# A change to a kernel

A Trainium2 kernel in raw Bass. Each change is traced through the code before it is run; then its result is given, and at the end why.

## The inputs

From the reference program:

~~~python
D_MODEL = 1024
BATCH = 1
SEQ = 512
DEPTH = 1
N_META = 16
BLOCK_Q = 128
EPS = 1e-6
NEG_INF = -1e30
SSM_WIDTH = D_MODEL // 2
SSM_GROUP = 16
SSM_GROUPS = SSM_WIDTH // SSM_GROUP
SSM_STATE = 64
DT_MIN = 1e-3
DT_MAX = 1e-1
ATT_HEADS = 4
QK_DIM = 64
V_DIM = 2 * QK_DIM
ATT_WIDTH = ATT_HEADS * V_DIM
QK_COLS = ATT_HEADS * 2 * QK_DIM
IN_COLS = SSM_WIDTH + 2 * QK_COLS + ATT_WIDTH + 2 * D_MODEL
SPLITS = (SSM_WIDTH,
          SSM_WIDTH + QK_COLS,
          SSM_WIDTH + 2 * QK_COLS,
          SSM_WIDTH + 2 * QK_COLS + ATT_WIDTH,
          SSM_WIDTH + 2 * QK_COLS + ATT_WIDTH + D_MODEL)
D_FF = ((8 * D_MODEL // 3 + 127) // 128) * 128
CONV_W = 3
DEPTH_2 = 2
CHUNK = 64
D_MIX = D_MODEL
GROUP_W = D_MIX // 4
NORM_EPS = 1e-6
MASK_VALUE = -1e30
GATE_FLOOR = 1e-20
A_KERNEL = 31
B_HEADS = 4
B_DK = GROUP_W // B_HEADS
B_DV = GROUP_W // B_HEADS
C_HEADS = 4
C_HEADDIM = GROUP_W // C_HEADS
C_GROUPS = 2
C_STATE = 128
C_CONV = 4
D_HEADS = 4
D_Q_RANK = 256
def setup_inputs(seed=0):
    out = dict(first_inputs(seed))
    for name, value in second_inputs(seed + 1).items():
        if name != "x":
            out[name + "_2"] = value
    return out
def setup_inputs(seed=0):
    import zlib
    import numpy as np
    out = dict(_drawn_inputs(seed))
    spreads = {}
    factors = {'ssm_a_re': 8.0,
     'ssm_a_im': 2.803,
     'ssm_log_dt': 2.808,
     'ssm_b_re': 3.942,
     'ssm_b_im': 3.935,
     'ssm_c_re': 3.981,
     'ssm_c_im': 3.941,
     'ssm_glu_b': 8.0,
     'q_norm_g': 4.218,
     'k_norm_g': 4.335,
     'subln_g': 3.981,
     'conv_b': 6.959,
     'post_norm_g_2': 3.042,
     'a_dw_b_2': 4.817,
     'a_ln_g_2': 8.0,
     'a_ln_b_2': 8.0,
     'a_pw_b_2': 5.95,
     'b_norm_g_2': 6.365,
     'c_norm_g_2': 3.848,
     'd_qa_g_2': 8.0,
     'd_kva_g_2': 8.0}
    for name, (base, spread) in spreads.items():
        noise = np.random.default_rng([zlib.crc32(name.encode()), seed]).standard_normal(out[name].shape)
        drawn = base * np.exp(spread * noise) if base else spread * noise
        out[name] = jnp.asarray(drawn.astype(out[name].dtype))
    for name, factor in factors.items():
        out[name] = (out[name] * factor).astype(out[name].dtype)
    return out
~~~

## The kernel

This version passes the check below. Parts that the changes do not touch are left out, as marked.

~~~python
from contextlib import ExitStack
import numpy as np
import concourse.bass as bass
from concourse import mybir
F32 = mybir.dt.float32
I32 = mybir.dt.int32
ACT = mybir.ActivationFunctionType
ALU = mybir.AluOpType
AX = mybir.AxisListType
P = 128
D = 1024
KD = D // P
# ... lines 13 to 20 left out
LAYERS = 2
NPROJ = 28
# ... lines 23 to 59 left out
NSW = 2048
# ... lines 61 to 64 left out
    order = [(0, x) for x in (0, 3, 1, 2, 4, 5, 6)] + [(1, x) for x in range(7)]
# ... lines 66 to 76 left out
READ = numbered([(i, x) for i in (0, 1) for x in (1, 2, 4, 5, 6)] + [(i, x) for i in (2, 3) for x in (1, 2, 5, 6)]
                + [(2, 4), (3, 4)] + [(i, x) for i in range(4, LAST) for x in (1, 2, 4, 5, 6) if (i, x) != EARLY] + [(LAST, x) for x in (1, 2, 5, 6, 4)])
# ... lines 79 to 83 left out
MIXED = (6, 8, 10, 12, 14, 16, 18, 20)
LATE = (22, 24, 26)
LATE_DST = {6: 8, 8: 0, 10: 2, 12: 4, 14: 10, 16: 12, 18: 14, 20: 20, 22: 26, 24: 24, 26: 22}
PAIRS = MIXED + LATE + (NPROJ, NPROJ + 2)
PRODUCTS = (0, 1, 2, 3, 5, 4, 6)
USE = {j: PRODUCTS for j in PAIRS}
# ... lines 90 to 95 left out
def place_of(j, x):
    return divmod(USE[j].index(x), 2)
def layer_loads():
    loads = []
    for j in range(NPROJ + KD):
        if j in PAIRS:
            loads += [(j, y) for y in range(4)]
        elif j - 1 not in PAIRS:
# ... lines 104 to 108 left out
NSUMS = LAYERS * (8 * len(PAIRS) + 2)
# ... lines 110 to 122 left out
    def __call__(self, name, add=1):
# ... lines 124 to 127 left out
def build(nc, a, out):
    with ExitStack() as ctx:
        def sb(name, shape, dt=F32):
            return ctx.enter_context(nc.sbuf_tensor(name, shape, dt))
        SEMS = {}
# ... lines 133 to 150 left out
        for name in ("par_in", "cst_in", "sc_far", "g_p", "ones_in", "eps_ready", "v_zero", "v_ready", "v_part", "o_turned", "v_fold", "s5_dt", "ys_gelu",
# ... lines 152 to 154 left out
                     "o_root", "o_norm", "glu_th", "ys_ready", "mix_ready", "h_ready", "ffc", "ffg", "small_in",
                     "b_tok", "a_sq", "gate_th", "c_th", "c_x", "c_acb", "c_cme", "d_root", "d_qe", "d_trig", "d_q",
                     "d_sc", "d_ex", "d_wt", "y_sq", "pos_in", "a_act", "a_dve", "a_mul", "b_act", "b_dve", "b_mul",
                     "b_zero", "c_act", "c_dve", "c_mul", "c_tok", "d_misc", "d_key", "d_mul", "d_tok", "d_tr", "g_used",
                     "par2_in", "w2_free", "x1_ready", "x2", "y_done", "dt_ready", "sq_sum", "y_sum", "sa_ready", "tb_ready", "snap", "ff_p", "ff_u", "n_read", "g_snap", "g_read", "g_c", "w_sums",
                     "late_copied", "late_added"):
            sem(name)
        ring = sb("ring", [P, WSLOTS, 1024])
        X = sb("X", [P, KD, T])
        HN = sb("HN", [P, KD, T])
        R = sb("R", [P, T])
        PJ = sb("PJ", [P, NPROJ, T])
        V = sb("V", [P, 5, 512])
        par1 = sb("params1", [P, NV1])
        cst = sb("consts", [P, NCC])
        SC = sb("SC", [P, NSC])
        def c(name, lo=0, n=None, rows=P):
            s, e = CC[name]
            return cst[0:rows, s + lo:e if n is None else s + lo + n]
# ... lines 174 to 271 left out
        SW = V[:].rearrange("p a b -> p (a b)")[:, 0:NSW]
        PAR2 = V[:].rearrange("p a b -> p (a b)")[:, NSW:NSW + LAYERS * NV2].rearrange("p (l c) -> p l c", l=LAYERS)
        def v2(l, name, k=0, m=1, rows=P):
            s_ = V2[name][0] + k
            return PAR2[0:rows, l, s_:s_ + m]
# ... lines 277 to 286 left out
        BS = SC[:, at[0]:at[0] + 2048].rearrange("p (h x q) -> p h x q", h=2, x=8)
# ... lines 288 to 341 left out
        LAYER0 = a["wst"].shape[0] - LAYERS * (NPROJ + KD)
        def ring_at(l, j, y=0):
            return (LAYER0 + NLOADS * l + LOAD_AT[j, y]) % WSLOTS
        def weight_blocks(l, j):
            w0, w1 = (a["wst"][LAYER0 + (NPROJ + KD) * l + j + x] for x in range(2))
            return w0[:, 0:512], w0[:, 512:1024], w1[:, 0:512], w1[:, 512:1024]
        def sum_block(l, j, x):
            y, z = place_of(j, x)
            return a["wsum"][l, PAIRS.index(j), y, :, 512 * z:512 * z + 512]
        def load_source(l, j, y):
            slot_ = a["wst"][LAYER0 + (NPROJ + KD) * l + j]
            if j not in PAIRS or USE[j][2 * y:2 * y + 2] == (0, 1):
                return slot_
            if y == 3:
                return weight_blocks(l, j)[3]
            return a["wsum"][l, PAIRS.index(j), y]
        def pair_block(l, j, x):
            y, z = place_of(j, x)
# ... lines 360 to 372 left out
        def _(sp):
# ... lines 374 to 378 left out
            def load(k, src=None):
                if k >= WSLOTS:
                    sp.wait_ge(*n(f"w_free{k % WSLOTS}"))
                src = w[k] if src is None else src
                sp.dma_start(ring[:, k % WSLOTS, 0:src.shape[1]], src).then_inc(SEMS[f"w_ready{k % WSLOTS}"], 16)
# ... lines 384 to 401 left out
            for l in range(LAYERS):
                for k, (j, y) in enumerate(LOADS):
                    if (j, y) == (PAIRS[0], 1):
                        sp.wait_ge(SEMS["w_sums"], 16 * (NSUMS // LAYERS) * (l + 1))
# ... lines 406 to 416 left out
            for h, q in enumerate(HE):
                for k0, k1 in EG[h]:
                    stored += 1
                    sp.wait_ge(SEMS["x2"], (LAYERS - 1) * 2 * KD + stored)
                    sp.dma_start(out[k0:k1, :, q].rearrange("a p c -> p a c"), XK[:, k0:k1, q]).then_inc(SEMS["out_done"], 16)
            sp.wait_ge(SEMS["out_done"], 16 * stored)
            sp.wait_ge(SEMS["x_again"], 16 * KD * (2 * LAYERS + 1))
        @block.tensor
        def _(pe):
# ... lines 426 to 453 left out
            for _ in range(3):
# ... lines 455 to 498 left out
            def warm(n_):
                for _ in range(n_):
# ... lines 501 to 703 left out
            pe.wait_ge(*n("o_norm"))
# ... lines 705 to 711 left out
            for i in range(2):
                for k in range(WSLOTS):
                    s = (2 + k) % 4
                    slot(s)
                    for x in range(2):
                        p = 2 * (k % 2) + x
                        put(p)
                        for h, q in enumerate(HQ):
                            for b in range(4):
                                src = PJ[:, (8 + b) if x == 0 else (4 + b), q]
                                if i == 0 and k == 0 and x == 1 and h == 0:
                                    pe.wait_ge(*n("o_turned"))
                                ins = mm(PS[p][:, h, 0:257], ring[:, s, (4 * x + b) * P:(4 * x + b) * P + P], src,
# ... lines 725 to 747 left out
            def product(i, x):
# ... lines 749 to 753 left out
                lo, hi = ([rows[:, r:r + 4, q] for q in half] for r in (0, 4))
                right = (lo[0], hi[0], TB[:, 1], TB[:, 0], hi[1], TB[:, 2], TB[:, 3])[x]
# ... lines 756 to 809 left out
            def down(g, xs):
# ... lines 811 to 821 left out
                for m in sorted({m for m, _ in steps}):
# ... lines 823 to 852 left out
            for l in range(LAYERS):
                def part(j, lo=0, hi=KD):
                    r, b = ring_at(l, j), in_bank(l, j)
                    if lo == 0:
                        slot(r)
                        take(b)
                    for i in range(lo, hi):
# ... lines 860 to 864 left out
                    if hi == KD:
# ... lines 866 to 869 left out
                def late(j, *products):
                    right = (HN[:, 0:4, HF[0]], HN[:, 4:8, HF[0]], SIDE[:, 1], SIDE[:, 0], HN[:, 4:8, HF[1]], SIDE[:, 2], SIDE[:, 3])
                    for x in products:
                        b = late_bank(l, j, x)
                        y, z = place_of(j, x)
                        if z == 0:
                            slot(ring_at(l, j, y))
                        if (j, x) == (PAIRS[0], 2):
# ... lines 878 to 892 left out
                def d_query(h):
                    x = (6, 7, 2, 3)[h]
                    take(x)
                    for b in range(2):
                        w0 = SWQ + (2 * h + b) * P
                        ins = mm(bank(x), SW[:, w0:w0 + P], CQ[:, b, :], start=(b == 0), stop=(b == 1))
                    ins.then_inc(SEMS[f"ba{x}"], 1)
                def d_keys(g):
                    for x in range(2):
                        take(4 + 2 * g + x)
                    for x in range(2):
                        b, hk = 4 + 2 * g + x, SWK + (2 * g + x) * 64
                        mm(bank(b)[64 * x:64 * x + 64], SW[:, hk:hk + 64], CK, start=True, stop=True).then_inc(SEMS[f"ba{b}"], 1)
                def d_values():
                    for x in range(2):
                        take(2 + x)
                        for t in (2 * x, 2 * x + 1):
                            ins = mm(bank(2 + x)[:, (t % 2) * 256:(t % 2) * 256 + 256], CK[:, t * P:t * P + P], SW[:, SWV:SWV + 256],
# ... lines 911 to 987 left out
                def b_out():
# ... lines 989 to 991 left out
                    for e in range(2):
                        pair = [(cc, (cc + e) % 2, slice(64 * ((cc + e) % 2), 64 * ((cc + e) % 2) + 64)) for cc in range(2)]
                        for t in range(4):
                            for cc, hh, rows in pair:
                                v0 = cc * P + 64 * hh
                                ins = mm(bank(6 + cc)[rows, t * P:t * P + P], VT[:, t, v0:v0 + 64], BS[:, hh, 4 * cc + t, :],
# ... lines 998 to 1022 left out
                def a_mix():
                    pe.wait_ge(*n("a_mul"))
                    for m in range(2):
                        take(6 + m)
                        for b in range(2):
                            o = SWP + (2 * m + b) * P
                            ins = mm(bank(6 + m), SW[:, o:o + P], CA[:, b, :], start=(b == 0), stop=(b == 1))
# ... lines 1030 to 1044 left out
                def c_turn(src, b0, who):
                    for x in range(2):
                        take(b0 + x)
                        for y in range(4):
                            t, cc = 2 * x + y // 2, y % 2
                            ins = nc.tensor.transpose(bank(b0 + x)[:, y * P:y * P + P], PJ2[:, src + cc, t * P:t * P + P], c("ident"))
# ... lines 1051 to 1091 left out
                def head(l, j, h, lo=0, hi=KD, first=False):
                    r = ring_at(l, j)
                    if lo == 0:
# ... lines 1095 to 1097 left out
                    for x in range(lo, hi):
# ... lines 1099 to 1103 left out
                    if hi == KD:
# ... lines 1105 to 1134 left out
                pe.wait_ge(*n("small_in", 16))
# ... lines 1136 to 1224 left out
                def out_pair(g, x):
                    j = NPROJ + 2 * g
                    right = (YLO[:, :, HF[0]], YHI[:, :, HF[0]], OSIDE[:, 1], OSIDE[:, 0], YHI[:, :, HF[1]], OSIDE[:, 2], OSIDE[:, 3])[x]
                    y, z = place_of(j, x)
# ... lines 1229 to 1245 left out
                HT = HF if l + 1 < LAYERS else HE
                def tail(i, h, lo=0, hi=KD):
                    r = ring_at(l, NPROJ + i)
                    q = HT[h]
                    if lo == 0:
# ... lines 1251 to 1253 left out
                    for x, src in enumerate((24, 25, 26, 27, 20, 21, 22, 23)):
                        if not lo <= x < hi:
                            continue
                        ins = mm(bank(out_bank(l, i))[:, 0:q.stop - q.start], ring[:, r, x * P:x * P + P], PJ2[:, src, q],
# ... lines 1258 to 1260 left out
                    if hi == KD:
# ... lines 1262 to 1288 left out
                if l + 1 < LAYERS:
                    pre_sum(0)
                tail(7, 1, 4, KD)
                if l + 1 < LAYERS:
# ... lines 1293 to 1303 left out
        def _(act):
# ... lines 1305 to 1314 left out
            def norm(src, ready, nb=2, width=H):
                log_exp()
                for k in range(KD):
                    ready(k)
                    af(HN[:, k, 0:nb * width], src[:, k, :], ACT.Square).then_inc(SEMS["sq_ready"], 1)
# ... lines 1320 to 1490 left out
            for _ in range(2):
# ... lines 1492 to 1545 left out
            def gelu():
                act.wait_ge(*n("ffc"))
                af(GL[:, :], CV[:, :], ACT.Gelu_apprx_tanh).then_inc(SEMS["ffg"], 1)
# ... lines 1549 to 1597 left out
            for l in range(LAYERS):
# ... lines 1599 to 1656 left out
                def b_rect(i):
                    m = 1 << i
                    act.wait_ge(SEMS["b_zero"], 1)
                    full(6)
                    full(7)
                    for b in range(P // (2 * m)):
                        r0 = 2 * m * b
                        ins = af(BS[r0:r0 + m, :, :, r0 + m:r0 + 2 * m],
# ... lines 1665 to 1843 left out
                for x in range(2):
                    rows = slice(64 * x, 64 * x + 64)
                    full(4 + x)
                    for cc in range(2):
                        src = slice(64 * ((x + cc) % 2), 64 * ((x + cc) % 2) + 64)
                        ins = af(RB[rows, cc, :], bank(4 + x)[src], ACT.Ln, bias=epsc[rows, 0:1], scale=1.0 / 64)
# ... lines 1850 to 1884 left out
                def out_square(i):
                    act.wait_ge(*n("late_added"))
                    af(PJ2[:, i, :], HNY[:, i, :], ACT.Square).then_inc(SEMS["y_sq"], 1)
                    if l + 1 == LAYERS:
                        af(HNY[:, i, :], HNY[:, i, :], ACT.Copy, scale=v2(l, "post", i))
                def evac_y(i, q):
                    b = out_bank(l, i)
                    full(b)
                    w = q.stop - q.start
                    af(PJ2[:, i, q], bank(b)[:, 0:w], ACT.Square).then_inc(SEMS["y_sq"], 1)
                    released(af(HNY[:, i, q], bank(b)[:, 0:w], ACT.Copy, scale=1.0 if l + 1 < LAYERS else v2(l, "post", i)), b)
                def half_root(b, q):
                    full(b)
                    released(af(R[:, q], bank(b)[:, 0:q.stop - q.start], ACT.Ln, bias=epsc[:, 0:1], scale=1.0 / D), b)
                    step(act.drain())
                    af(R[:, q], R[:, q], ACT.Exp, scale=-0.5).then_inc(SEMS["rms_root"], 1)
                def squares(k0, q):
                    for k in range(k0, k0 + 4):
                        act.wait_ge(*n("x2"))
                        af(HN[:, k, q], XK[:, k, q], ACT.Square).then_inc(SEMS["sq_ready"], 1)
                more = l + 1 < LAYERS
                HT = HF if more else HE
                for g, x in OUT_ORDER:
                    out_copied(g, x)
                    if (g, x) == (0, 0):
                        late_gate(26, HF[0])
                    if (g, x) == (0, 3):
                        log_exp()
                    if (g, x) in ((1, 1), (1, 2)):
                        out_square(x - 1)
                out_square(2)
                out_square(3)
                for i in range(4, KD):
                    evac_y(i, HT[0])
                half_root(2, HT[0])
                evac_y(4, HT[1])
                if more:
                    squares(0, HF[0])
                evac_y(5, HT[1])
                if more:
                    squares(4, HF[0])
                evac_y(6, HT[1])
                if more:
                    half_root(3, HF[0])
                evac_y(7, HT[1])
                half_root(2, HT[1])
                if more:
                    head(l + 1, 0, HF[0])
                    squares(0, HF[1])
                    head(l + 1, 1, HF[0])
                    squares(4, HF[1])
                    head(l + 1, 2, HF[0])
                    half_root(3, HF[1])
                    head(l + 1, 3, HF[0])
        @block.gpsimd
        def _(pool):
            n = Tally("pool", pool, SEMS)
            tt = nc.gpsimd.tensor_tensor
            def step(ins):
                ins.then_inc(SEMS["pool_step"], 1)
                pool.wait_ge(*n("pool_step"))
            nc.gpsimd.memset(SS[:, :, :, 0:1], 0.0)
            nc.gpsimd.memset(TOEP[:, :, :], 0.0).then_inc(SEMS["toep_z"], 1)
            pool.wait_ge(*n("trig"))
            pool.wait_ge(*n("dk"))
            pool.wait_ge(*n("cc"))
            nc.gpsimd.memset(DK.rearrange("p a (i n) -> p (a i) n", i=4)[:, :, 0:1], 0.0)
            def outer(dst, r, s, a):
                x = (CO, SI)[r][:, a::4, 17:28].unsqueeze(3).broadcast_to([P, 4, S5A, S5B])
                y = (CO, SI)[s][:, a::4, 5:17].unsqueeze(2).broadcast_to([P, 4, S5A, S5B])
                return tt(dst.rearrange("p (i b j) -> p i b j", i=4, b=S5A), x, y, ALU.mult)
            for a_ in range(4):
                if a_ == 3:
                    pool.wait_ge(*n("s5_ph_free"))
                pr, pi = PHASES[a_]
                outer(pr, 0, 0, a_)
                outer(PT[:, 0, :], 1, 1, a_)
                outer(pi, 0, 1, a_)
                step(outer(PT[:, 1, :], 1, 0, a_))
                tt(pr, pr, PT[:, 0, :], ALU.subtract)
                step(tt(pi, pi, PT[:, 1, :], ALU.add))
                pool.sem_inc(SEMS["s5_ph"], 1)
                if a_ == 2:
                    pool.wait_ge(*n("toep_k"))
                    for s_ in range(4):
                        rows = slice(32 * s_, 32 * s_ + 32)
                        o = TOEP[rows, :, 96 - 32 * s_:P - 32 * s_]
                        ins = tt(o, o, RAW[rows, 4, :, :], ALU.add)
# ... lines 1973 to 2005 stand in the diff
                    pool.wait_ge(*n("w2_free"))
                    pool.dma_start(SW[:, :], a["small"][l + 1]).then_inc(SEMS["small_in"], 16)
        @block.vector
        def _(dve):
            n = Tally("dve", dve, SEMS)
            v = nc.vector
            tt, stt, ts = v.tensor_tensor, v.scalar_tensor_tensor, v.tensor_scalar
            def link(ins):
                ins.then_inc(SEMS["dve_step"], 1)
                dve.wait_ge(*n("dve_step"))
            def mark(name):
                dve.drain().then_inc(SEMS[name], 1)
            def post(name):
                dve.sem_inc(SEMS[name], 1)
            def join():
                link(dve.drain())
            v.memset(XS.rearrange("p a r n -> p (a r n)")[:, 0:512], 1.0)
            v.memset(epsc[:, 0:1], EPS)
            v.memset(epsc[:, 1:2], 1e-5)
            v.memset(epsc[:, 2:3], 1.0)
            v.memset(junk[:, :], 0.0).then_inc(SEMS["eps_ready"], 1)
            for p in range(4):
                dve.sem_inc(SEMS[f"free{p}"], 1)
            dve.wait_ge(SEMS["par_in"], 16)
            dt, ard, th, t5, th4, th16, th48, fr, nfi, w = (s5c[:, k, :] for k in range(10))
            are, aim = (par1[:, V1[k][0]:V1[k][1]] for k in ("are", "aim"))
            LR, LI = LRI[:, 0], LRI[:, 1]
            lam0 = V1["lam"][0]
            lamv = par1[:, lam0:lam0 + 256].rearrange("p (a b c) -> p a b c", a=2, b=2)
            link(tt(T2[:, 0, 0:128].rearrange("p (a c) -> p a c", a=2), lamv[:, :, 0, :], lamv[:, :, 1, :], ALU.mult))
            v.tensor_reduce(lamc[:, 0:2], T2[:, 0, 0:128].rearrange("p (a c) -> p a c", a=2), AX.X, ALU.add)
            ts(lamc[:, 5:6], v1("qg"), 0.125, None, ALU.mult)
            ts(lamc[:, 6:7], v1("subg"), 1.0 - LAM_INIT, None, ALU.mult)
            ts(glub2[:, :], par1[:, V1["glub"][0]:V1["glub"][1]], 0.5, None, ALU.mult)
            dve.wait_ge(SEMS["ones_in"], 16)
            dve.wait_ge(SEMS["s5_dt"], 1)
            def reduced(x, k):
                link(ts(k, x, 1.0 / (2 * np.pi), MAGIC, ALU.mult, ALU.add))
                link(ts(k, k, -MAGIC, None, ALU.add))
                for part in PI2:
                    link(stt(x, k, -part, x, ALU.mult, ALU.add))
            def col16(x, m):
                return x.unsqueeze(2).broadcast_to([P, 16, m])
            def mults(lo, m):
                return c("mult", lo, m).unsqueeze(1).broadcast_to([P, 16, m])
            tt(ard, are, dt, ALU.mult)
            link(tt(th, aim, dt, ALU.mult))
            tt(MG[:, :, :], col16(ard, 5), mults(0, 5), ALU.mult)
            reduced(th, t5)
            link(ts(th4, th, 4.0, None, ALU.mult))
            reduced(th4, t5)
            def squares_half(h):
                for k in range(5, KD):
                    dve.wait_ge(SEMS["sq_ready"], KD * h + k + 1)
                    link(tt(HN[:, k, HX[h]], HN[:, k, HX[h]], HN[:, k - 1, HX[h]], ALU.add))
                post("sq_sum")
            def norm_half(h):
                for k in range(KD):
                    dve.wait_ge(SEMS[f"x_in{4 * h + k // 2}"], 16)
                dve.wait_ge(*n("rms_root"))
                for k in range(KD):
                    stt(HN[:, k, HX[h]], X[:, k, HX[h]], v1("g1", k), R[:, HX[h]], ALU.mult, ALU.mult).then_inc(SEMS["hn_ready"], 1)
            squares_half(0)
            link(ts(th16, th4, 4.0, None, ALU.mult))
            reduced(th16, t5)
            norm_half(0)
            link(ts(th48, th16, 3.0, None, ALU.mult))
            reduced(th48, t5)
            tt(SI[:, :, 0:5], col16(th, 5), mults(0, 5), ALU.mult)
            tt(SI[:, :, 5:17], col16(th4, S5B), mults(5, S5B), ALU.mult)
            link(tt(SI[:, :, 17:28], col16(th48, S5A), mults(17, S5A), ALU.mult))
            sa, ca, ka = SIN[:, 0:448], COS[:, 0:448], T2[:, 0, 0:448]
            squares_half(1)
            norm_half(1)
            reduced(sa, ka)
            link(ts(ca, sa, float(np.pi / 2), None, ALU.add))
            link(ts(ka, ca, float(np.pi), -2 * float(np.pi), ALU.is_gt, ALU.mult))
            link(tt(ca, ca, ka, ALU.add))
            ts(ca, ca, PIF, -PIF, ALU.min, ALU.max)
            link(ts(sa, sa, PIF, -PIF, ALU.min, ALU.max))
# ... lines 2086 to 2203 left out
            def gate_sums(i, late):
# ... lines 2205 to 2209 left out
                a11, a12 = ring[:, sa, 0:512], ring[:, sa, 512:1024]
                a21, a22 = ring[:, sv, 0:512], ring[:, sv, 512:1024]
                s1, s2, s3, s4 = (GS[:, i % 2, x] for x in range(4))
                if not late:
                    tt(s3, a11, a21, ALU.subtract)
                    link(tt(s1, a21, a22, ALU.add))
                else:
                    link(tt(s2, s1, a11, ALU.subtract))
                    link(tt(s4, a12, s2, ALU.subtract))
# ... lines 2219 to 2286 left out
            tt(OR[:, :, :], OR[:, :, :], o.unsqueeze(2).broadcast_to([P, 5 * HEADS, P]), ALU.mult).then_inc(SEMS["o_norm"], 1)
            dve.wait_ge(*n("o_norm"))
# ... lines 2289 to 2292 left out
            def sums(i):
# ... lines 2294 to 2297 left out
                a11, a12 = ring[:, sa, 0:512], ring[:, sa, 512:1024]
                a21, a22 = ring[:, sv, 0:512], ring[:, sv, 512:1024]
                s1, s2, s3, s4 = (SA[:, i % 2, x] for x in range(4))
                tt(s3, a11, a21, ALU.subtract)
                link(tt(s1, a21, a22, ALU.add))
                link(tt(s2, s1, a11, ALU.subtract))
                link(tt(s4, a12, s2, ALU.subtract))
# ... lines 2305 to 2308 left out
            def side_sums(lo, hi):
                link(tt(TB[:, 1], hi[1], TB[:, 0], ALU.subtract))
                post("tb_ready")
                link(tt(TB[:, 2], hi[1], lo[1], ALU.subtract))
                post("tb_ready")
                link(tt(TB[:, 3], hi[0], TB[:, 1], ALU.subtract))
# ... lines 2315 to 2342 left out
            def out_first(i):
                x0, (u2, _) = X[:, 2 * i, half[0]], kept_sums(i)
# ... lines 2345 to 2351 left out
            def out_over(i):
                x0, (u2, _) = X[:, 2 * i, half[1]], kept_sums(i)
# ... lines 2354 to 2365 left out
            def out_last(i):
                x1, (_, u3) = X[:, 2 * i + 1, half[1]], kept_sums(i)
# ... lines 2368 to 2416 left out
            def times(j):
                dve.wait_ge(*n("ffg"))
# ... lines 2419 to 2431 left out
            lo, hi = quarters(HN[:, :, :])
            link(tt(TB[:, 0], lo[1], lo[0], ALU.subtract))
            post("tb_ready")
            side_sums(lo, hi)
# ... lines 2436 to 2541 left out
            dve.wait_ge(SEMS["par2_in"], 16)
# ... lines 2543 to 2550 left out
            for l in range(LAYERS):
# ... lines 2552 to 2581 left out
                def taps(cc, lo, hi):
                    for tap in range(lo, hi):
# ... lines 2584 to 2622 left out
                def b_pick(i):
                    m = 1 << i
                    for hh in range(2):
                        got(6 + hh)
                        o = BS[:, hh].rearrange("p x (b s m) -> p x b s m", s=2, m=m)[:, :, :, 1, :]
# ... lines 2628 to 2630 left out
                def b_next(i):
# ... lines 2632 to 2634 left out
                    pairs = lambda x: x.rearrange("p a t -> p (a t)").rearrange("p (b s m) -> p b s m", s=2, m=m)
                    q, k, tot = pairs(BQ)[:, :, 1, :], pairs(BK)[:, :, 0, :], TOT[i].rearrange("p (b s) -> p b s", s=2)
# ... lines 2637 to 2869 left out
                if l == 0:
                    dve.wait_ge(SEMS["b_zero"], 1)
# ... lines 2872 to 2970 left out
                def y_sums(lo, hi, q):
                    for k in range(lo, hi):
# ... lines 2973 to 2975 left out
                def residual(h):
                    q = HF[h]
                    dve.wait_ge(*n("rms_root"))
                    for k in range(KD):
                        link(stt(PJ2[:, 8 + k, q], HNY[:, k, q], v2(l, "post", k), R[:, q], ALU.mult, ALU.mult))
                        tt(XK[:, k, q], XK[:, k, q], PJ2[:, 8 + k, q], ALU.add).then_inc(SEMS["x2"], 1)
                        if l + 1 < LAYERS and 3 <= k <= 6:
# ... lines 2983 to 2998 left out
                if l + 1 == LAYERS:
# ... lines 3000 to 3022 left out
                if l + 1 < LAYERS:
                    half_norm(HF[0])
                residual(1)
                if l + 1 < LAYERS:
# ... lines 3027 to 3030 left out
def slices(lo, n):
    return [slice(lo + P * k, lo + P * k + P) for k in range(n)]
def table(spec, values):
    out = np.zeros((P, sum(n for _, n in spec)), np.float32)
# ... lines 3035 to 3041 left out
def layout(x):
# ... lines 3043 to 3061 left out
    for l in range(LAYERS):
# ... lines 3063 to 3118 left out
    small, par2 = [], []
# ... lines 3120 to 3123 left out
    for l in range(LAYERS):
# ... lines 3125 to 3135 left out
        small.append(np.concatenate([
            np.concatenate([qb, qb[..., 64:][..., swap]], 3).transpose(1, 2, 0, 3).reshape(P, -1),
            kvb[:, :, 0].reshape(P, -1), kvb[:, :, 1].reshape(P, -1), pw.transpose(1, 2, 0, 3).reshape(P, -1)], 1))
        par2.append(par)
    z["small"] = np.stack(small)
    z["par2"] = np.stack(par2, 1)
# ... lines 3142 to 3151 left out
def kernel(**inputs):
# ... lines 3153 to 3157 left out
    aps["wsum"] = nc.dram_tensor("wsum", (LAYERS, len(PAIRS), 3, P, 1024), F32, kind="Internal").ap()
# ... lines 3159 to 3162 left out
~~~

## The check

Each version is built for the chip and then run in the instruction-level simulator with its race detector on. The run must end, and the outputs must be finite and agree with the reference within bounds. A version can fail by a data race, a semaphore race, a deadlock, NaN or inf, wrong values, a read of memory that it has not written, or a refusal by the build. The simulator fills memory that was never written with NaN and refuses most reads of bytes that still belong to an earlier tile.

## Change 1, to the kernel above

~~~diff
--- before.py
+++ after.py
@@ -1973,33 +1973,39 @@
                     step(ins)
                     pool.sem_inc(SEMS["toep"], 1)
                     nc.gpsimd.memset(V[:, 0, :], 0.0).then_inc(SEMS["v_zero"], 1)
-            pool.wait_ge(SEMS["o_norm"], 1)
-            pool.dma_start(PAR2[:, :, :], a["par2"]).then_inc(SEMS["par2_in"], 16)
-            pool.dma_start(SW[:, :], a["small"][0]).then_inc(SEMS["small_in"], 16)
-            nc.gpsimd.memset(BS[:, :, :, :], 0.0).then_inc(SEMS["b_zero"], 1)
-            pool.wait_ge(SEMS["ffg"], 1)
-            pairs = [(l, j) for l in range(LAYERS) for j in PAIRS]
+            pairs = [[(l, j) for j in PAIRS[p:p + 2]] for l in range(LAYERS) for p in range(0, len(PAIRS), 2)]
             sums = [0]
             def sum_step(l, j, x, src, **how):
                 pool.dma_start(sum_block(l, j, x), src, **how).then_inc(SEMS["w_sums"], 16)
                 sums[0] += 1
             def sums_landed():
                 pool.wait_ge(SEMS["w_sums"], 16 * sums[0])
-            for l, j in pairs:
-                a11, a12, a21, a22 = weight_blocks(l, j)
-                for x, src in ((3, a21), (2, a11), (5, a21), (4, a12)):
-                    sum_step(l, j, x, src)
-                sums_landed()
-                sum_step(l, j, 3, a22, accum_op=ALU.add)
-                sum_step(l, j, 5, a11, accum_op=ALU.add)
-                sums_landed()
-                sum_step(l, j, 2, sum_block(l, j, 3), accum_op=ALU.add)
-                sums_landed()
-                sum_step(l, j, 4, sum_block(l, j, 2), accum_op=ALU.add)
-                if place_of(j, 1) != (0, 1):
-                    sum_step(l, j, 0, a11)
-                    sum_step(l, j, 1, a12)
-                sums_landed()
+            def weight_sums(lo, hi):
+                for group in pairs[lo:hi]:
+                    two_pairs = [(l, j, weight_blocks(l, j)) for l, j in group]
+                    for l, j, (a11, a12, a21, a22) in two_pairs:
+                        for x, src in ((3, a21), (2, a11), (5, a21), (4, a12)):
+                            sum_step(l, j, x, src)
+                    sums_landed()
+                    for l, j, (a11, a12, a21, a22) in two_pairs:
+                        sum_step(l, j, 3, a22, accum_op=ALU.add)
+                        sum_step(l, j, 5, a11, accum_op=ALU.add)
+                    sums_landed()
+                    for l, j, _ in two_pairs:
+                        sum_step(l, j, 2, sum_block(l, j, 3), accum_op=ALU.add)
+                    sums_landed()
+                    for l, j, (a11, a12, a21, a22) in two_pairs:
+                        sum_step(l, j, 4, sum_block(l, j, 2), accum_op=ALU.add)
+                        if place_of(j, 1) != (0, 1):
+                            sum_step(l, j, 0, a11)
+                            sum_step(l, j, 1, a12)
+                    sums_landed()
+            weight_sums(0, 6)
+            pool.wait_ge(SEMS["o_norm"], 1)
+            pool.dma_start(PAR2[:, :, :], a["par2"]).then_inc(SEMS["par2_in"], 16)
+            pool.dma_start(SW[:, :], a["small"][0]).then_inc(SEMS["small_in"], 16)
+            nc.gpsimd.memset(BS[:, :, :, :], 0.0).then_inc(SEMS["b_zero"], 1)
+            weight_sums(6, len(pairs))
             assert sums[0] == NSUMS
             for l in range(LAYERS):
                 if l + 1 < LAYERS:
~~~

### Trace

1. The diff in order.
 - `pool.wait_ge(SEMS["o_norm"], 1)`, the DMAs into `PAR2` (`par2_in`) and `SW` (`small_in`), and the `BS` memset (`b_zero`) move below a first batch of weight sums.
 - `pool.wait_ge(SEMS["ffg"], 1)` is removed.
 - `pairs` becomes a list of groups of up to two `(l, j)`.
 - The sum loop becomes `weight_sums(lo, hi)`, with both pairs of a group in each stage. It touches DRAM `wst`, DRAM `wsum` and semaphore `w_sums`.
 - `weight_sums(0, 6)` stands before the `o_norm` wait and `weight_sums(6, len(pairs))` after the memset.

2. The grouping by hand. `PAIRS = MIXED + LATE + (NPROJ, NPROJ + 2)` gives 8 + 3 + 2 = 13 entries: 6, 8, 10, 12, 14, 16, 18, 20, 22, 24, 26, 28, 30. For each layer `p` runs 0, 2, ..., 12, so there are seven groups, the last holding only j = 30. With two layers `len(pairs)` is 14. Groups 0 to 5 hold (0,6) to (0,28), group 6 is (0,30), groups 7 to 13 are layer 1. No group mixes layers, because `p` restarts for each `l`.

3. Does `assert sums[0] == NSUMS` hold? One pair issues 4 + 2 + 1 + 1 = 8 steps, plus 2 where `place_of(j, 1) != (0, 1)`. `NSUMS = LAYERS * (8 * len(PAIRS) + 2)` = 2 * 106 = 212. The old loop issued the same eight and the same conditional two for each pair and met the same assertion. Every pair is visited once over the ranges 0..6 and 6..14, so the total is still 212.

4. First group, (0,6) and (0,8). Stage one issues four copies for each pair, eight in all, and waits for 16 * 8 = 128. Stage two issues block 3 += a22 and block 5 += a11 for each pair, four DMAs, and waits for 192. Stage three issues block 2 += block 3, two DMAs, and waits for 224. Stage four issues block 4 += block 2, two DMAs, and waits for 256. Every accumulate finds its destination landed by an earlier full-total wait, and every `sum_block` source landed too. The Trainium skill's DMA page warns that an accumulate beside another access of its bytes loses data, and that two DMAs on one queue are unordered, so each stage must itself be disjoint.

5. Can two DMAs of one stage overlap? For the default order (0, 1, 2, 3, 5, 4, 6), `place_of` gives 2 at (1,0), 3 at (1,1), 5 at (2,0), 4 at (2,1). The four destinations are separate 512-column halves. Pairs differ in `PAIRS.index(j)`, so the second pair has another slab. In stage three block 2 is written and block 3 read; in stage four block 4 is written and block 2 read; the conditional copies write blocks 0 and 1. The overrides of `USE` are in lines left out, but each product has one index in an order, so places within a pair stay distinct. Nothing overlaps.

6. Are the values the same? S3 = a21 + a22, S5 = a21 + a11, S2 = a11 + S3, S4 = a12 + S2. Each pair keeps its own four weight blocks in the tuple of `two_pairs`, so the loop names are rebound before use in stages two and four. Stage three unpacks `_` and uses no weight block. The arithmetic per pair is unchanged.

7. Can a shared count let a wait pass early? The skill's DMA page states that two in-flight DMAs on one semaphore make an intermediate value meaningless. Pool waits only for `16 * sums[0]`, the sum of everything issued, so no later DMA exists to fill it. SP waits for `16 * (NSUMS // LAYERS) * (l + 1)`, which is 1696 and 3392. Layer 0 ends after group 6 with 106 steps, and group 7 starts only after Pool has seen 1696. A group spanning layers would have broken this; step 2 excludes it. The last wait is at 3392, so layer 1 is equally exact.

8. What does the early batch need? It reads `a["wst"]`, an external input, and `wsum`, which only `sum_step` writes in the printed lines. It touches no SBUF tensor, so running it before `o_norm` disturbs neither `V`, `SC` nor the ring. SP loads may read `wst` at the same time, which is read against read. SP loads from `wsum` begin behind the (6, 1) wait on 1696; (6, 0) is read from `wst` if its order begins (0, 1), as the default does.

9. Does the moved block keep its protection? `PAR2` and `SW` are views of `V`, and `BS` is a view of `SC`. All three writes still stand after `pool.wait_ge(SEMS["o_norm"], 1)`, in their old order. The consumers wait for `par2_in`, `small_in` and `b_zero`; they get them later, never earlier. The `v_zero` memset of `V[:, 0, :]` is ahead as before.

10. Did the `ffg` wait guard anything else? After it came only the sums and the later `SW` reload of layer 1. That reload has `pool.wait_ge(*n("w2_free"))` directly before it, and this is the wait that releases `SW`. The old `ffg` wait was a raw threshold, not a `Tally` call, so its removal shifts no counted wait.

11. Is there a cycle? Groups 0 to 5 wait only on their own DMAs. Pool then waits for `o_norm`, produced by Vector from the attention phase, whose ring loads come earlier in SP order than the layers' loop. SP stops at (6, 1) until group 6 is done, and group 6 needs only `o_norm`. Formerly it needed `o_norm` and `ffg`, so the new dependence is a subset. Vector's waits on `par2_in` and `b_zero` stand after its own `o_norm` increment. No edge returns.

12. Build legality: `accum_op` stays on the Pool queue, where the skill places accumulating DMAs, and shapes are the same [128, 512]. At most eight sum DMAs are outstanding instead of four, each with rows of 2 KiB; no printed line sets a limit that this meets.

13. Weighing. The riskiest new access is the pair of interleaved accumulate chains in `wsum`; it is closed by disjoint slabs and by `sums_landed()` between stages. The SP wait at 1696 is closed by groups that never span layers. The `SW` reload is closed by `w2_free`. No fault is found, and the forecast is that the version passes.

Verdict before the run: it passes the check (chance of passing: 92 in 100).

### Result

The version passed the check. It also gave the right result on a Trainium2 chip.

## Why change 1 passed

A near version failed with a data race:

~~~text
RaceCondition: Single-core race (core 0)
READ(wsum) without proper synchronization with prior op WRITE(wsum) that updates w_sums to 1712, but this READ only waited on w_sums >= 1696. Both are SDMA packets (numbered per (queue, engine) ring, over the whole run, in the order their producers registered them): prior is packets on SWDGE queue 0 (qPoolDynamic) engines 0,1,2,3,4,5,6,7,8,9,10,11,12,13,14,15 (#108 on engine 0); current is packets on HWDGE queue of SP (qSPDynamicHW) engines 0,1,2,3,4,5,6,7,8,9,10,11,12,13,14,15 (#200 on engine 0): different DMA queues, and nothing but a waited semaphore orders packets across queues. Remedy: wa [cut]
[cut]
~~~

From that version to this one:

~~~diff
--- before.py
+++ after.py
@@ -1974,5 +1974,5 @@
                     pool.sem_inc(SEMS["toep"], 1)
                     nc.gpsimd.memset(V[:, 0, :], 0.0).then_inc(SEMS["v_zero"], 1)
-            pairs = [(l, j) for l in range(LAYERS) for j in PAIRS]
+            pairs = [[(l, j) for j in PAIRS[p:p + 2]] for l in range(LAYERS) for p in range(0, len(PAIRS), 2)]
             sums = [0]
             def sum_step(l, j, x, src, **how):
@@ -1982,6 +1982,6 @@
                 pool.wait_ge(SEMS["w_sums"], 16 * sums[0])
             def weight_sums(lo, hi):
-                for p in range(lo, hi, 2):
-                    two_pairs = [(l, j, weight_blocks(l, j)) for l, j in pairs[p:p + 2]]
+                for group in pairs[lo:hi]:
+                    two_pairs = [(l, j, weight_blocks(l, j)) for l, j in group]
                     for l, j, (a11, a12, a21, a22) in two_pairs:
                         for x, src in ((3, a21), (2, a11), (5, a21), (4, a12)):
@@ -2001,10 +2001,10 @@
                             sum_step(l, j, 1, a12)
                     sums_landed()
-            weight_sums(0, 12)
+            weight_sums(0, 6)
             pool.wait_ge(SEMS["o_norm"], 1)
             pool.dma_start(PAR2[:, :, :], a["par2"]).then_inc(SEMS["par2_in"], 16)
             pool.dma_start(SW[:, :], a["small"][0]).then_inc(SEMS["small_in"], 16)
             nc.gpsimd.memset(BS[:, :, :, :], 0.0).then_inc(SEMS["b_zero"], 1)
-            weight_sums(12, len(pairs))
+            weight_sums(6, len(pairs))
             assert sums[0] == NSUMS
             for l in range(LAYERS):
~~~

The easiest place to break is the border between the layers. SP reads layer `l`'s sums after `sp.wait_ge(SEMS["w_sums"], 16 * (NSUMS // LAYERS) * (l + 1))`, which for l = 0 is 16 * 106 = 1696. That count does not show that all of layer 0's sums have landed unless layer 0's 106 steps all come first.

`PAIRS` has 13 entries. This version builds groups with `for l in range(LAYERS) for p in range(0, len(PAIRS), 2)`, so j = 30 of layer 0 stands alone and `sums_landed()` closes it before any layer 1 step.

The near version sliced a flat list of 26 with `pairs[p:p + 2]`. Its seventh group held (0, 30) and (1, 6). Stage one of that group spent four increments on layer 1, so 1696 could be met while accumulates of (0, 30) were still to come. The message shows this: a `wsum` write that brings `w_sums` to 1712, the 107th step, against an SP read that waited only for 1696. Which pair wrote and which block was read is not printed; likely both belong to (0, 30).

The rule comes from the message: only a waited semaphore orders packets across queues. The Trainium skill's DMA page agrees that nothing else orders a dependent DMA. Changing `weight_sums(0, 12)` to `weight_sums(0, 6)` only rescales the same split.

The trace in hindsight. The forecast was right. Step 7 decided it, using step 2: it named the exact fault of the near version, "A group spanning layers would have broken this", and closed it with the restart of `p`. The counts hold when redone: 13 pairs, 14 groups, 212 steps, thresholds 1696 and 3392, and 128, 192, 224, 256 for the first group if it makes no conditional copies. Steps 5 and 8 rest partly on the `USE` overrides left out, and step 11 on left-out attention code. The run settles those doubts: no overlap, early read or deadlock was reported, and the chip's result was right.

To carry over. When a loop over work items is batched and a consumer on another queue waits for a per-layer total, check with an odd item count that no batch mixes layers; a correct grand total does not show it.
